# A change to a kernel

A Trainium2 kernel in raw Bass. Each change is traced through the code before it is run; then its result is given, and at the end why.

## The inputs

From the reference program:

~~~python
D_MODEL = 1024
BATCH = 1
SEQ = 256
DEPTH = 2
DEC_BATCH = 1
DEC_SEQ = 1024
PAST_LEN = 128
HEAD_DIM = 64
D_MIX = D_MODEL
ATT_WIDTH = D_MIX // 4
ATT_HEADS = ATT_WIDTH // HEAD_DIM
ATT_KV_HEADS = ATT_HEADS // 2
ATT_GROUP = ATT_HEADS // ATT_KV_HEADS
WINDOW = 128
BLOCK = 128
REL_BUCKETS = 32
REL_MAX_DIST = 128
SSD_WIDTH = D_MIX // 2
SSD_HEADS = SSD_WIDTH // HEAD_DIM
SSD_STATE = 64
SSD_GROUPS = 2
SSD_CONV = 5
SSD_CHUNK = 128
SSD_CONV_DIM = SSD_WIDTH + 2 * SSD_GROUPS * SSD_STATE
MLSTM_WIDTH = D_MIX // 4
MLSTM_HEADS = MLSTM_WIDTH // HEAD_DIM
MLSTM_CHUNK = 128
N_EXPERTS = 16
EC_CAPACITY = 2
EXPERT_FF = D_MODEL // 2
RMS_EPS = 1e-6
IN_SPLITS = (ATT_WIDTH, ATT_KV_HEADS * HEAD_DIM, ATT_KV_HEADS * HEAD_DIM,
             SSD_WIDTH, SSD_CONV_DIM, 2 * SSD_HEADS,
             MLSTM_WIDTH, MLSTM_WIDTH, MLSTM_WIDTH, MLSTM_WIDTH, 2 * MLSTM_HEADS, 2 * MLSTM_HEADS)
D_IN = sum(IN_SPLITS)
kernel_name = 'hybrid_bidir_attn_ssd_mlstm_ec_moe'
~~~

The reference program's inputs, by name, type and shape:

~~~text
x_prompt: float32 [1, 256, 1024]
x_sample: float32 [1, 1024, 1024]
mix_norm: float32 [2, 1024]
w_in: float32 [2, 1024, 2848]
attn_q_norm: float32 [2, 64]
attn_k_norm: float32 [2, 64]
attn_sink: float32 [2, 4]
rel_bias: float32 [32, 4]
ssd_conv_w: float32 [2, 5, 768]
ssd_conv_b: float32 [2, 768]
ssd_dt_bias: float32 [2, 2, 8]
ssd_a_log: float32 [2, 2, 8]
ssd_d: float32 [2, 8]
ssd_norm: float32 [2, 512]
mlstm_i_bias: float32 [2, 2, 4]
mlstm_f_bias: float32 [2, 2, 4]
mlstm_norm: float32 [2, 256]
w_out: float32 [2, 1024, 1024]
ffn_norm: float32 [2, 1024]
router: float32 [2, 1024, 16]
w_gate: float32 [2, 16, 1024, 512]
w_up: float32 [2, 16, 1024, 512]
w_down: float32 [2, 16, 512, 1024]
~~~

## The kernel

This version passes the check below. Parts that the changes do not touch are left out, as marked.

~~~python
import concourse.bass as bass
from concourse import mybir
from contextlib import ExitStack
import numpy as np
DEPTH, D = 2, 1024
SEQS = (256, 1024)
T = sum(SEQS)
P = 128
NC = T // P
NP = SEQS[0] // P
KD = D // P
HD = 64
SH, MH, AH = 8, 4, 4
# ... lines 14 to 19 left out
NEG = -1e30
# ... lines 21 to 30 left out
SLICES = [("xbc", 1024), ("xbc", 1280), ("xbc", 1536), ("z", 512), ("z", 768), ("qk", 1808), ("qk", 2064),
          ("v", 2320), ("o", 2576), ("att", 0), ("att", 256)]
GROUPS = [(0, 512), (512, 512), (1024, 256)]
UNITS = []
# ... lines 35 to 40 left out
U_XBC, U_Z, U_QK, U_VO, U_ATT = 0, 18, 38, 50, 70
# ... lines 42 to 56 left out
STEPS = [i for i in range(NC) if has_next(i)]
# ... lines 58 to 67 left out
def program(nc, wi, wo, wga, wup, wdn, par, cst, onehot, xp, xs_in, yp, ys, btab, h2p, h2s, flip):
# ... lines 69 to 72 left out
    with ctx:
# ... lines 74 to 76 left out
        MID = sb("MID", 2 * NC * 512 + 2 * 1284 + 2 * NC * 256 + 5120 + NC * 516)
        RING = sb("RING", 2 * KD * 256)
        SCR = sb("SCR", 4096)
        TMP = sb("TMP", 1536)
        cstt = sb("cstt", NCST)
        part = sb("part", NPAR)
        bias = sb("bias", AH * 384)
        small = sb("small", 1980)
        idxs = sb("idxs", E, U32)
        idxg = sb("idxg", NQ, U32)
        idxp = sb("idxp", E, U32)
# ... lines 88 to 93 stand in the diff
            o += n
            return MID[:, o - n:o]
# ... lines 96 to 104 left out
        qk_at = o
        QK = take(5120).rearrange("p (f t) -> p f t", f=4)
# ... lines 107 to 112 stand in the diff
        PREVM = MID[:, pv_at:pv_at + 2 * NC * 130].rearrange("p (d c h e) -> p d c h e", d=2, c=NC, h=2)
        QT = MID[:, bc_at:bc_at + 2 * T].rearrange("p (j t) -> p j t", j=2)
        WO = MID[:, pv_at:pv_at + KD * D].rearrange("p (k n) -> p k n", k=KD)
# ... lines 116 to 121 left out
        DM = SCR[:, :].rearrange("p (b d n) -> p b d n", b=2, d=2)
# ... lines 123 to 126 left out
        DMM = SCR[:, 0:2048].rearrange("p (b d h t) -> p b d h t", b=2, d=2, h=MH)
        KT = RING[:, 0:T]
        PSC = [SCR[:, 1536 * b:1536 * (b + 1)].rearrange("p (h k) -> p h k", h=AH) for b in range(2)]
        ident, tri = cstt[:, 0:P], [cstt[:, P:2 * P], cstt[:, 2 * P:3 * P]]
        ones1 = cstt[:, 3 * P:3 * P + 1]
        bia = bias[:, :].rearrange("p (h k) -> p h k", h=AH)
        EW = [MID[:, j * 12288:(j + 1) * 12288] for j in range(2)]
# ... lines 134 to 166 left out
        def tiny(n, parts=P):
            nonlocal small_at
            small_at += n
            return small[0:parts, small_at - n:small_at]
# ... lines 171 to 186 left out
        AL = per(tiny(NC * 24), 12)
        CS = per(tiny(NC * 24), 12)
        ECS = per(tiny(NC * 24), 12)
        WS = per(tiny(NC * 16), 8)
        DECG = per(tiny(NC * 8), 4)
        U = per(tiny(NC * 8), 4)
        MCOL = per(tiny(NC * 8), 4)
        SC = per(tiny(NC * 8), 4)
        EML = per(tiny(NC * 8), 4)
        WM = per(tiny(NC * 8), 4)
        SOLD = tiny(NC * 4).rearrange("p (d c n) -> p d c n", d=2, c=NC)
        NEGA = tiny(16)
        MPREV = tiny(2 * NC, 4).rearrange("p (d c) -> p d c", d=2)
# ... lines 200 to 206 stand in the diff
        assert small_at <= 1980, small_at
        def sem(name):
# ... lines 209 to 212 left out
        def layer_sem(name):
            layer_sems.append(sem(name))
            return layer_sems[-1]
# ... lines 216 to 239 left out
        xbc_made = layer_sem("xbc_made")
        xs_kept = layer_sem("xs_kept")
# ... lines 242 to 248 stand in the diff
        xsd_made = layer_sem("xsd_made")
        y_squared = layer_sem("y_squared")
# ... lines 251 to 260 stand in the diff
        a_squared = layer_sem("a_squared")
        a_rooted = layer_sem("a_rooted")
# ... lines 263 to 271 left out
        act_chain = layer_sem("act_chain")
# ... lines 273 to 293 left out
        md_exp = layer_sem("md_exp")
# ... lines 295 to 307 left out
        dve_chain = layer_sem("dve_chain")
# ... lines 309 to 314 left out
        urow_made = layer_sem("urow_made")
        rows_read = layer_sem("rows_read")
        rows_made = layer_sem("rows_made")
# ... lines 318 to 324 stand in the diff
        kt_turned = layer_sem("kt_turned")
# ... lines 326 to 332 stand in the diff
        a_turned = layer_sem("a_turned")
        a_normed = layer_sem("a_normed")
# ... lines 335 to 353 left out
        with nc.Block() as block:
            @block.sync
            def _(sp):
                sp.dma_start(cstt[:, :], cst[:, :]).then_inc(setup, 16)
                sp.dma_start(SCR[0:33, 0:NREL + AH], onehot[:, :]).then_inc(setup, 16)
                sp.dma_start(HT[:, 0:P], flip[:, :]).then_inc(setup, 16)
                sp.dma_start(yp[:, :], xp[:, :]).then_inc(x_copied[0], 16)
                sp.wait_ge(setup, 50)
                sp.dma_start(btab[:, 0:NREL], SCR[0:AH, 1024:1024 + NREL]).then_inc(setup, 16)
                sp.dma_start(ys[0:256, :], xs_in[0:256, :]).then_inc(x_copied[1], 16)
                sp.wait_ge(setup, 66)
                sp.dma_start(HT[:, P:P + AH * 384].rearrange("p (h k) -> p h k", h=AH),
                             bass.AP(tensor=btab.tensor, offset=0, ap=[[1, P], [512, AH], [1, 384]])).then_inc(setup, 16)
                for j in range(1, SEQS[1] // 256):
                    rows = slice(256 * j, 256 * (j + 1))
                    sp.dma_start(ys[rows, :], xs_in[rows, :]).then_inc(x_copied[1 + j], 16)
                sp.wait_ge(setup, 82)
# ... lines 371 to 387 left out
            def link(ins, to=own):
                n[to.num] = n.get(to.num, 0) + 1
                ins.then_inc(to, 1)
                eng.wait_ge(to, n[to.num])
# ... lines 392 to 394 left out
        with nc.Fori(0, DEPTH) as layer:
          with nc.Block() as block:
            @block.sync
            def _(sp):
                def load_parameters():
                    sp.dma_start(part[:, :], par[bass.ds(layer * P, P), :]).then_inc(par_loaded, 16)
# ... lines 401 to 408 left out
                def ring_load(i):
                    if i >= 2:
                        sp.wait_ge(slice_used, i - 1)
                    c0 = SLICES[i][1]
                    sp.dma_start(ring[i % 2], wi[bass.ds(layer * D, D), c0:c0 + 256]
                                 .rearrange("(k p) n -> p k n", p=P)).then_inc([ring_loaded0, ring_loaded1][i % 2], 16)
                def expert_load(e):
                    if e >= 2:
                        sp.wait_ge(gu_made, KF * (e - 1))
                    for dst, src in ((EG, wga), (EU, wup)):
                        sp.dma_start(dst[e % 2], src[bass.ds(layer * (E * D) + e * D, D), :]
                                     .rearrange("(k p) n -> p k n", p=P)).then_inc([ew_loaded0, ew_loaded1][e % 2], 16)
                    if e >= 2:
                        sp.wait_ge(down_part, 3 * (e - 1))
                    sp.dma_start(ED[e % 2], wdn[bass.ds(layer * (E * FF) + e * FF, FF), :]
                                 .rearrange("(k p) n -> p k n", p=P)).then_inc([ed_loaded0, ed_loaded1][e % 2], 16)
                for c in range(NC):
                    if c >= 4:
                        sp.wait_ge(ht_made, 2 * (c - 3))
                    if c % 2 == 0:
                        sp.wait_ge(x_copied[c // 2], 16)
                    sp.dma_start(XN[c % 4], x_rows(c)).then_inc(x_loaded[c % 4], 16)
                    if c == 1:
# ... lines 432 to 439 stand in the diff
                for c in range(2):
                    sp.dma_start(XO[c], x_rows(ORDER[c])).then_inc([xo_loaded0, xo_loaded1][c], 16)
                for c in range(NC):
                    sp.wait_ge(op_added, 2 * c + 2)
                    sp.dma_start(x_rows(ORDER[c]), XO[c % 2]).then_inc(x_stored[c % 2], 16)
                    sp.wait_ge(n2_scaled, c + 1)
                    sp.dma_start(h2_rows(ORDER[c]), H2[c % 2]).then_inc(h2_stored[c % 2], 16)
                    if c + 2 < NC:
                        sp.wait_ge(x_stored[c % 2], 16 * (c // 2 + 1))
                        sp.dma_start(XO[c % 2], x_rows(ORDER[c + 2])).then_inc([xo_loaded0, xo_loaded1][c % 2], 16)
                    if c == NC - 2:
                        sp.wait_ge(yt_made, 2 * NC)
                        expert_load(0)
                sp.wait_ge(op_made, 2 * NC)
# ... lines 454 to 456 left out
            def _(pool):
# ... lines 458 to 474 left out
                for n, i in enumerate(STEPS):
                    if n >= 2:
                        pool.wait_ge(state_made, n - 1)
                    for d in range(2):
                        c = scan_chunk(d, i)
                        link(pool.tensor_tensor(DXS[:, n % 2, d, :].rearrange("p (h e) -> p h e", h=SH),
# ... lines 481 to 487 stand in the diff
                                            pattern=[[0, SH], [sgn, P]], channel_multiplier=-sgn), d_masked)
                ssd_mask(0, 0)
                ssd_mask(0, 1)
                for c in range(NC + 1):
# ... lines 492 to 497 stand in the diff
                    if c >= 1:
                        pool.wait_ge(y_squared, c)
# ... lines 500 to 502 left out
                        ssd_mask(c + 1, 1)
# ... lines 504 to 513 stand in the diff
                    rroot(QKS[:, c, :], QKS[:, c, :], 6, 1.0 / HD, EPS, a_rooted)
                ml_mask(0, 0)
                ml_mask(0, 1)
                for c in range(NC + 1):
# ... lines 518 to 520 left out
                    if c >= 1:
                        pool.wait_ge(h_summed, c)
                        rroot(rsb, ssb, MH, 4.0 / HD, 4 * EPS, h_rooted)
                    if c >= 1:
                        attn_root(c - 1)
                for c in range(QK_FIRST, NC):
                    pool.wait_ge(a_turned, c - 1)
                    n = QKN[c % 2]
                    link(pool.tensor_tensor(n[:, 0:256].rearrange("p (j g e) -> p g j e", j=2, g=2),
                                            Z[:, c, 0:256].rearrange("p (g j e) -> p g j e", j=2, g=2),
                                            QKS[:, c, 0:4].rearrange("p (g j) -> p g j", g=2).unsqueeze(3).to_broadcast([P, 2, 2, HD]),
                                            ALU.mult))
                    link(pool.tensor_tensor(n[:, 256:384].rearrange("p (h e) -> p h e", h=2),
                                            Z[:, c, 256:384].rearrange("p (h e) -> p h e", h=2),
                                            QKS[:, c, 4:6].unsqueeze(2).to_broadcast([P, 2, HD]), ALU.mult), a_normed_late)
# ... lines 536 to 571 left out
            def _(act):
# ... lines 573 to 583 left out
                link(act.activation(NEGA, pr("alog"), ACT.Exp), softplus_exp)
                act.wait_ge(softplus_in, 1)
                link(act.activation(SPE, SPE, ACT.Exp, scale=-1.0), softplus_exp)
                def evac(u):
                    sl, kind, f, g = UNITS[u]
                    act.wait_ge(proj_made, u + 1)
                    src = ps[:, u % 2, :]
                    if kind == "xbc":
# ... lines 592 to 596 left out
                        if g == 0:
                            link(act.copy(RAW[f % 2][:, 2:258], src[:, 0:256]))
                            link(act.copy(RAW[f % 2][:, 260:516], src[:, 256:512]), proj_read)
                        else:
                            link(act.copy(RAW[f % 2][:, t0 + 4:t0 + 4 + n], src[:, 0:n]), proj_read)
                    elif kind == "z":
                        if u == U_Z:
                            act.wait_ge(wm_ready, 1)
                        link(act.copy(Z[:, g, f * 256:(f + 1) * 256], src[:, 0:256]), proj_read)
                    elif kind == "qk":
# ... lines 607 to 612 stand in the diff
                    else:
                        link(act.copy(Z[:, g, f * 256:(f + 1) * 256], src[:, 0:256]), proj_read)
                def conv_tanh(f):
# ... lines 616 to 619 left out
                    link(act.activation(XF[f % 2][:, 0:1282], ACC[f % 2][:, 0:1282], ACT.Tanh, scale=0.5), tanh_done)
# ... lines 621 to 633 left out
                link(act.activation(ECS, CS, ACT.Exp))
                link(act.activation(TMC, TMC, ACT.Exp))
# ... lines 636 to 647 left out
                link(act.activation(SC, DRC, ACT.Exp, scale=-1.0))
                link(act.activation(EML, BM, ACT.Exp, scale=-1.0), m_exps)
# ... lines 650 to 654 left out
                link(act.activation(WM, WMX, ACT.Exp), wm_ready)
# ... lines 656 to 664 left out
                for j, (c0, n) in enumerate(((0, 4), (4, 4), (8, 2))):
                    act.wait_ge(b_turned, j + 1)
                    link(act.copy(BT[:, c0:c0 + n, :], ps[:, 2 + j % 2, 0:n * P].rearrange("p (c n) -> p c n", c=n)), b_kept)
                for n in range(len(STEPS)):
# ... lines 669 to 675 stand in the diff
                evac(U_QK - 1)
                ssd_exp(0, 1)
                for c in range(NC + 1):
# ... lines 679 to 682 left out
                    if c < NC:
                        link(act.activation(TMP[:, 1024:1536], Z[:, c, :], ACT.Tanh, scale=0.5), z_tanh)
# ... lines 685 to 687 left out
                    if c < NC:
                        if c + 1 < NC:
                            ssd_exp(c + 1, 0)
                        evac(U_QK + 3 * c)
                        evac(U_QK + 3 * c + 1)
                        if c + 1 < NC:
                            ssd_exp(c + 1, 1)
                        evac(U_QK + 3 * c + 2)
                evac(U_ATT - 2)
# ... lines 697 to 707 stand in the diff
                    if c + 1 < NC:
                        ml_exp(c + 1, 0)
                    if c >= 2:
                        act.wait_ge(h_done, c - 1)
                    link(act.activation(OTH[c % 2], O[:, c, :], ACT.Tanh, scale=0.5), o_tanh)
# ... lines 713 to 715 left out
                def attn_exps(c):
# ... lines 717 to 720 left out
                    for h in range(AH):
                        v = PSC[c % 2][:, h, 0:nk * P]
                        link(act.activation(v, v, ACT.Exp, bias=ANMX[c % 2][:, h:h + 1], accum_out=ADEN[c % 2][:, h:h + 1]))
                    link(act.activation(AESK[c % 2], AESK[c % 2], ACT.Exp), sink_exp)
# ... lines 725 to 763 left out
            def _(dve):
                link = counter(dve, dve_chain)
                def tt(out, a, b, op, to=dve_chain):
                    link(dve.tensor_tensor(out, a, b, op), to)
# ... lines 768 to 774 left out
                def wide(a, n):
                    return a.unsqueeze(2).to_broadcast([a.shape[0], a.shape[1], n])
                def quarter(b):
                    return ps[:, b, :].rearrange("p (k t) -> p k t", k=4)
# ... lines 779 to 836 left out
                link(dve.tensor_copy(CS, ps[:, 5, 0:240].rearrange("p (c d n) -> p c d n", c=NC, d=2)))
                link(dve.tensor_copy(TOT, ps[:, 6, 0:240].rearrange("p (c d n) -> p c d n", c=NC, d=2)))
                tt(TMC, TOT[:, :, :, 0:8], CS[:, :, :, 0:8], ALU.subtract)
                for d in range(2):
                    tt(U[:, :, d, :], G[:, :, 16 + 4 * d:20 + 4 * d], CS[:, :, d, 8:12], ALU.subtract,
                       cs_read if d == 1 else dve_chain)
                conv(1)
                silu(0)
# ... lines 845 to 854 stand in the diff
                link(dve.tensor_copy(GROW, ps[0:4, 4, 256:276].rearrange("p (d c) -> p d c", d=2)), rows_read)
                for d in range(2):
                    for i in range(NC):
                        c = scan_chunk(d, i)
                        u, m = UROW[:, d, c * P:(c + 1) * P], MROW[:, d, c * P:(c + 1) * P]
                        if i in (0, NP):
                            link(dve.memset(MPREV[:, d, c:c + 1], NEG))
# ... lines 862 to 867 left out
                for d in range(2):
                    tt(UROW[:, d, :].rearrange("p (c t) -> p c t", c=NC), MROW[:, d, :].rearrange("p (c t) -> p c t", c=NC),
                       MPREV[:, d, :].unsqueeze(2).to_broadcast([4, NC, P]), ALU.subtract, rows_made)
# ... lines 871 to 873 left out
                link(dve.tensor_copy(MCOL, ps[:, 5, 0:80].rearrange("p (c d n) -> p c d n", c=NC, d=2)), mcol_kept)
                link(dve.tensor_copy(DRC, ps[:, 5, 80:160].rearrange("p (c d n) -> p c d n", c=NC, d=2)))
                tt(BM, MCOL, CS[:, :, :, 8:12], ALU.add, mcol_read)
# ... lines 877 to 879 left out
                tt(WMX, U, ps[:, 6, 0:80].rearrange("p (c d n) -> p c d n", c=NC, d=2), ALU.subtract, wm_diff)
# ... lines 881 to 890 left out
                for n, i in enumerate(STEPS):
                    dve.wait_ge(state_made, n + 1)
                    for d in range(2):
                        c, cn = scan_chunk(d, i), scan_chunk(d, i + 1)
                        tt(TMP[:, 0:256].rearrange("p (h e) -> p h e", h=4), PREV[:, d, c, :].rearrange("p (h e) -> p h e", h=4),
                           wide(DECG[:, c, d, :], HD), ALU.mult)
                        tt(PREV[:, d, cn, :], ps[:, 4, 256 * d:256 * d + 256], TMP[:, 0:256], ALU.add,
                           state_kept if d == 1 else dve_chain)
# ... lines 899 to 910 stand in the diff
                        dve.wait_ge(d_exp, 2 * c + d + 1)
                        cb = ps[:, 4, 0:256].rearrange("p (g t) -> p g t", g=2)
                        for g in range(2):
                            v = DM[:, c % 2, d, g * 512:(g + 1) * 512].rearrange("p (h t) -> p h t", h=4)
                            tt(v, v, cb[:, g, :].unsqueeze(1).to_broadcast([P, 4, P]), ALU.mult, w_made)
                def ssd_output(c):
                    dve.wait_ge(y_made, c + 1)
# ... lines 918 to 921 left out
                    for d in range(2):
                        tt(t.rearrange("p (g h e) -> p g h e", g=2, h=4),
                           ps[:, 6:8, 256 * d:256 * d + 256].rearrange("p g (h e) -> p g h e", h=4),
                           ECS[:, c, d, 0:8].rearrange("p (g h) -> p g h", g=2).unsqueeze(3).to_broadcast([P, 2, 4, HD]), ALU.mult, y_read if d == 1 else dve_chain)
# ... lines 926 to 941 left out
                def weigh_keys(n):
# ... lines 943 to 945 left out
                    for d in range(2):
                        c = scan_chunk(d, STEPS[n])
                        tt(heads(WK[n % 2][:, 256 * d:256 * d + 256], 4), heads(ps[:, 4 + 2 * (n % 2), 256 * d:256 * d + 256], 4),
                           wide(WM[:, c, d, :], HD), ALU.mult, wk_made)
                weigh_keys(0)
                for n, i in enumerate(STEPS):
                    if n + 1 < len(STEPS):
                        weigh_keys(n + 1)
                    dve.wait_ge(mstate_made, n + 1)
                    for d in range(2):
                        c, cn = scan_chunk(d, i), scan_chunk(d, i + 1)
                        tmp = TMP[:, 1024:1154].rearrange("p (h e) -> p h e", h=2)
# ... lines 958 to 968 stand in the diff
                        dve.wait_ge(md_exp, 2 * c + d + 1)
                        tt(DMM[:, c % 2, d], DMM[:, c % 2, d], quarter(2), ALU.mult, mw_made)
# ... lines 971 to 973 left out
                def ml_read(c):
                    dve.wait_ge(nd_made, c + 1)
                    for d in range(2):
                        tt(t4.rearrange("p (j q) e -> p q j e", q=2),
                           ps[:, 4:8:3, 130 * d:130 * d + 130].rearrange("p q (j e) -> p q j e", j=2),
                           SC[:, c, d, :].rearrange("p (j q) -> p q j", q=2).unsqueeze(3).to_broadcast([P, 2, 2, 65]), ALU.mult)
                        tt(nd[d], heads(ps[:, 5 + d, 0:260], 4), t4, ALU.add, nd_read)
                def ml_output(c):
# ... lines 982 to 987 left out
                    for d in range(2):
                        tt(hd if d else hs, nd[d][:, :, 0:HD], wide(rec[:, 4 * d:4 * d + 4], HD), ALU.mult)
# ... lines 990 to 1001 left out
                def attn_norm(c):
# ... lines 1003 to 1006 left out
                    tt(n[:, 0:256].rearrange("p (j g e) -> p g j e", j=2, g=2),
                       Z[:, c, 0:256].rearrange("p (g j e) -> p g j e", j=2, g=2),
                       QKS[:, c, 0:4].rearrange("p (g j) -> p g j", g=2).unsqueeze(3).to_broadcast([P, 2, 2, HD]), ALU.mult)
                    tt(heads(n[:, 256:384], 2), heads(Z[:, c, 256:384], 2), wide(QKS[:, c, 4:6], HD), ALU.mult, a_normed)
# ... lines 1011 to 1016 left out
                def attn_shift(c):
# ... lines 1018 to 1024 left out
                    tt(v, ps[:, 2:6, 0:nk * P], bia[:, :, b0:b0 + nk * P], ALU.add, s_read)
                    link(dve.tensor_reduce(out=m, in_=v, axis=AX, op=ALU.max))
# ... lines 1027 to 1046 stand in the diff
                        attn_norm(c - 4)
                    if c + 1 < NC:
# ... lines 1049 to 1061 left out
                def attn_output(c):
# ... lines 1063 to 1067 left out
                    tt(heads(Z[:, c, 0:256], 4), heads(ps[:, c % 2, 0:256], 4), wide(r, HD), ALU.mult, a_done)
# ... lines 1069 to 1193 left out
            def _(pe):
                fence = counter(pe, pe_fence)
                def mm(out, a, b, start=True, stop=True):
                    return pe.matmul(out, a, b, start=start, stop=stop)
# ... lines 1198 to 1227 left out
                def unit(u):
                    sl, kind, f, g = UNITS[u]
                    pe.wait_ge([ring_loaded0, ring_loaded1][sl % 2], 16 * (sl // 2 + 1))
                    if u >= 2:
                        pe.wait_ge(proj_read, u - 1)
                    for k in range(KD):
                        if kind in ("xbc", "qk"):
                            t0, n = GROUPS[g]
                            last = mm(ps[:, u % 2, 0:n], ring[sl % 2][:, k, (f % 2) * P:(f % 2 + 1) * P], hT[:, k, t0:t0 + n],
                                      k == 0, k == KD - 1)
                        else:
                            last = mm(ps[:, u % 2, 0:256], hT[:, k, g * P:(g + 1) * P], ring[sl % 2][:, k, :], k == 0, k == KD - 1)
                    last.then_inc(proj_made, 1)
                    if u in LAST_UNIT:
                        pe.wait_ge(proj_made, u + 1)
                        pe.sem_inc(slice_used, 1)
                def turn_xs(f):
                    pe.wait_ge(xbc_made, f + 1)
                    for j, (c0, n) in enumerate(((0, 4), (4, 4), (8, 2))):
                        if f or j == 2:
                            pe.wait_ge(xs_kept, 3 * f + (1 if j == 2 else 0))
                        for c in range(c0, c0 + n):
                            last = pe.transpose(ps[:, 2 + j % 2, (c - c0) * P:(c - c0 + 1) * P],
                                                XF[f % 2][:, tcol(c):tcol(c) + P], ident)
                        last.then_inc(xs_turned, 1)
                pe.wait_ge(gate_rows_kept, NC)
                for u in range(0, 6):
                    unit(u)
                pe.wait_ge(al_made, 2)
                csp = ps[:, 5, 0:240].rearrange("p (c d n) -> p c d n", c=NC, d=2)
                for d in range(2):
                    mm(csp[:, :, d, :], tri[d], AL[:, :, d, :])
                last = mm(ps[:, 6, 0:240], ones1.to_broadcast([P, P]), AL)
                last.then_inc(cs_made, 1)
                for u in range(6, 9):
                    unit(u)
                pe.wait_ge(cs_read, 1)
# ... lines 1265 to 1270 stand in the diff
                last.then_inc(urow_made, 1)
                unit(9)
                pe.wait_ge(rows_read, 1)
                turn_xs(0)
                for u in range(10, 12):
                    unit(u)
                pe.wait_ge(rows_made, 2)
                for d in range(2):
                    for c in range(NC):
                        for row, at in ((MROW, 0), (UROW, 80)):
                            last = mm(ps[:, 5, at + c * 8 + d * 4:at + c * 8 + d * 4 + 4], row[:, d, c * P:(c + 1) * P], ident[0:4, 0:4])
                last.then_inc(mcol_made, 1)
                turn_xs(1)
                for u in range(12, 15):
                    unit(u)
# ... lines 1286 to 1289 left out
                for d in range(2):
                    at = ident[:, last_of(d):last_of(d) + 1]
                    mm(mlp[:, :, d, :], at.to_broadcast([P, P]), MCOL[:, :, d, :])
                    for q in range(2):
                        last = mm(sop[64 * q:64 * q + 64, d], at.to_broadcast([P, HD]),
# ... lines 1295 to 1297 left out
                for u in range(15, 18):
                    unit(u)
                turn_xs(3)
                for u in range(U_Z, U_Z + Z_AHEAD):
                    unit(u)
                pe.wait_ge(xbc_made, 5)
                pe.wait_ge(xs_kept, 12)
                for j, (c0, n) in enumerate(((0, 4), (4, 4), (8, 2))):
                    if j == 2:
                        pe.wait_ge(b_kept, 1)
                    for c in range(c0, c0 + n):
                        last = pe.transpose(ps[:, 2 + j % 2, (c - c0) * P:(c - c0 + 1) * P], BC[:, 0, tcol(c):tcol(c) + P], ident)
                    last.then_inc(b_turned, 1)
                pe.wait_ge(b_kept, 3)
                for n, i in enumerate(STEPS):
                    for u in z_units(n):
                        unit(u)
                    pe.wait_ge(dxs_made, 2 * n + 2)
                    if n >= 1:
                        pe.wait_ge(state_kept, n)
                    for d in range(2):
                        for g in range(2):
# ... lines 1320 to 1332 stand in the diff
                        pe.wait_ge(w_made, 4 * c)
                    fence(mm(ps[:, 4, 0:P], BC[0:64, 0, t:t + P], BC[0:64, 1, t:t + P]))
                    mm(ps[:, 4, P:2 * P], BC[64:P, 0, t:t + P], BC[64:P, 1, t:t + P]).then_inc(cb_made, 1)
                def ssd_sum(c):
# ... lines 1337 to 1340 left out
                    for h in range(SH):
                        for d in range(2):
                            mm(ps[:, 5, h * HD:(h + 1) * HD], DM[:, c % 2, d, h * P:(h + 1) * P], XS[:, c, h * HD:(h + 1) * HD],
                               d == 0, d == 1)
                    for d in range(2):
                        for g in range(2):
# ... lines 1347 to 1366 stand in the diff
                unit(U_ATT - 2)
                unit(U_ATT - 1)
# ... lines 1369 to 1371 left out
                def turn_keys(n):
                    if n >= 2:
                        pe.wait_ge(wk_made, 2 * (n - 1))
                    for d in range(2):
                        c = scan_chunk(d, STEPS[n])
                        for q in range(2):
                            last = pe.transpose(ps[:, 4 + 2 * (n % 2), 256 * d + q * P:256 * d + (q + 1) * P],
                                                QK[:, 2 + q, c * P:(c + 1) * P], ident)
                    last.then_inc(kt_turned, 1)
                turn_keys(0)
                unit(U_ATT)
                for n, i in enumerate(STEPS):
                    if n + 1 < len(STEPS):
                        turn_keys(n + 1)
                    unit(U_ATT + 1 + n)
# ... lines 1387 to 1389 left out
                    for d in range(2):
                        c = scan_chunk(d, i)
                        for h in range(MH):
                            q = h % 2
                            last = mm(ps[64 * q:64 * q + 64, 5 + 2 * (n % 2), 256 * d + 65 * (h // 2):256 * d + 65 * (h // 2) + 65],
                                      WK[n % 2][:, 256 * d + HD * h:256 * d + HD * (h + 1)], V[:, c, h, :])
                    last.then_inc(mstate_made, 1)
# ... lines 1397 to 1411 stand in the diff
                    for h in (0, 2, 1, 3):
                        if h == 1:
                            fence(last)
                        b = 64 * (h % 2)
                        last = mm(ps[:, 2, h * P:(h + 1) * P], QK[b:b + 64, 2 + h // 2, c * P:(c + 1) * P],
                                  QK[b:b + 64, h // 2, c * P:(c + 1) * P])
                    last.then_inc(st_made, 1)
                def ml_sum(c):
# ... lines 1420 to 1422 left out
                    for d in range(2):
                        for h in range(MH):
                            mm(ps[:, 5 + d, 65 * h:65 * h + 65], DMM[:, c % 2, d, h, :], V[:, c, h, :])
                    for h in (0, 2, 1, 3):
                        b = 64 * (h % 2)
                        for d in range(2):
# ... lines 1429 to 1443 stand in the diff
                    if c < QK_FIRST:
                        pe.wait_ge(a_normed, c + 1)
# ... lines 1446 to 1451 left out
                    for j in range(3):
                        last = pe.transpose(ps[:, (c + 1) % 2, j * P:(j + 1) * P], QKN[c % 2][:, j * P:(j + 1) * P], ident)
                    last.then_inc(a_turned, 1)
                def scores(c):
# ... lines 1456 to 1459 left out
                    for h in range(AH):
                        g, j = h // 2, h % 2
                        last = mm(ps[:, 2 + h, 0:nk * P], QT[64 * g:64 * g + 64, j, c * P:(c + 1) * P],
# ... lines 1463 to 1661 left out
    arrays.update(flip=np.ascontiguousarray(np.eye(P, dtype=np.float32)[::-1]), par=parameters(x), cst=cst, onehot=np.concatenate([hot, table], axis=1),
                  x_prompt=np.ascontiguousarray(x["x_prompt"][0]), x_sample=np.ascontiguousarray(x["x_sample"][0]))
# ... lines 1664 to 1675 left out
~~~

## The check

Each version is built for the chip and then run in the instruction-level simulator with its race detector on. The run must end, and the outputs must be finite and agree with the reference within bounds. A version can fail by a data race, a semaphore race, a deadlock, NaN or inf, wrong values, a read of memory that it has not written, or a refusal by the build. The simulator fills memory that was never written with NaN and refuses most reads of bytes that still belong to an earlier tile.

## Change 1, to the kernel above

~~~diff
--- before.py
+++ after.py
@@ -88,6 +88,8 @@
         idxus = sb("idxus", CAPS, U32, 2 * E)
         idxup = sb("idxup", CAPP, U32, E)
         ps = ctx.enter_context(nc.psum_tensor("ps", [P, 8, 512], F32))
+        csr = nc.dram_tensor("cs_rows", (24 * NC, P), F32, kind="Internal").ap()
+        mrr = nc.dram_tensor("m_rows", (8 * NC, P), F32, kind="Internal").ap()
         o = 0
         def take(n):
             nonlocal o
@@ -107,6 +109,7 @@
         VO = take(NC * 516)
         V = VO[:, 0:NC * 260].rearrange("p (c h e) -> p c h e", c=NC, h=MH)
         O = VO[:, NC * 260:NC * 516].rearrange("p (c n) -> p c n", c=NC)
+        CSROW = MID[0:12 * NC, qk_at + 2568:qk_at + 2568 + 2 * P].rearrange("p (j t) -> p j t", j=2)
         XF = [MID[:, qk_at + 1284 * j:qk_at + 1284 * (j + 1)] for j in range(2)]
         UROW = VO[0:4, 0:2 * T].rearrange("p (d t) -> p d t", d=2)
         MROW = VO[0:4, 2 * T:4 * T].rearrange("p (d t) -> p d t", d=2)
@@ -200,7 +203,6 @@
         GROW = tiny(2 * NC, 4).rearrange("p (d c) -> p d c", d=2)
         ss, rs = tiny(NC), tiny(NC)
         ssb, rsb, halfn, den, rec, mx = (tiny(8) for _ in range(6))
-        MR = tiny(P, 8 * NC)
         AMX, AESK, ANMX, ADEN = ([tiny(AH) for _ in range(2)] for _ in range(4))
         gts, gtp = tiny(E), tiny(E)
         dslice = tiny(1)
@@ -242,7 +244,12 @@
         ws_made = layer_sem("ws_made")
         state_made = layer_sem("state_made")
         dxs_made = layer_sem("dxs_made")
-        csb_read = layer_sem("csb_read")
+        csrow_made = layer_sem("csrow_made")
+        csrow_stored = layer_sem("csrow_stored")
+        mrow_stored = layer_sem("mrow_stored")
+        cs_loaded = [layer_sem(f"cs_loaded{j}") for j in range(2)]
+        m_loaded = [layer_sem(f"m_loaded{j}") for j in range(2)]
+        d_shifted = layer_sem("d_shifted")
         d_masked = layer_sem("d_masked")
         y_gated = layer_sem("y_gated")
         y_read = layer_sem("y_read")
@@ -251,10 +258,7 @@
         y_rooted = layer_sem("y_rooted")
         mcol_made = layer_sem("mcol_made")
         v_ones = layer_sem("v_ones")
-        mb_read = layer_sem("mb_read")
         st_made = layer_sem("st_made")
-        mrow_made = layer_sem("mrow_made")
-        mrow_kept = layer_sem("mrow_kept")
         md_masked = layer_sem("md_masked")
         h_summed = layer_sem("h_summed")
         h_rooted = layer_sem("h_rooted")
@@ -318,7 +322,6 @@
         mcol_kept = layer_sem("mcol_kept")
         mlast_made = layer_sem("mlast_made")
         state_kept = layer_sem("state_kept")
-        csb_made = layer_sem("csb_made")
         y_made = layer_sem("y_made")
         cb_made = layer_sem("cb_made")
         w_made = layer_sem("w_made")
@@ -326,7 +329,6 @@
         mstate_made = layer_sem("mstate_made")
         wk_made = layer_sem("wk_made")
         mstate_kept = layer_sem("mstate_kept")
-        mb_made = layer_sem("mb_made")
         nd_made = layer_sem("nd_made")
         mw_made = layer_sem("mw_made")
         nd_read = layer_sem("nd_read")
@@ -432,8 +434,36 @@
                         load_parameters()
                     if c in (3, 5):
                         ring_load(c // 2 - 1)
-                for i in range(2, len(SLICES)):
+                ring_load(2)
+                sp.wait_ge(csrow_made, 1)
+                sp.dma_start(csr.rearrange("(j r) t -> r j t", j=2), CSROW).then_inc(csrow_stored, 16)
+                sp.wait_ge(rows_made, 2)
+                for d in range(2):
+                    sp.dma_start(mrr.rearrange("(c d h) t -> d h c t", c=NC, d=2)[d],
+                                 MROW[:, d, :].rearrange("p (c t) -> p c t", c=NC)).then_inc(mrow_stored, 16)
+                for i in range(3, 7):
                     ring_load(i)
+                def cs_load(c):
+                    if c >= 2:
+                        sp.wait_ge(y_made, c - 1)
+                    sp.dma_start(DM[:, c % 2],
+                                 bass.AP(tensor=csr.tensor, offset=c * 24 * P, ap=[[0, P], [12 * P, 2], [1, 8 * P]])).then_inc(cs_loaded[c % 2], 16)
+                def m_load(c):
+                    if c >= 2:
+                        sp.wait_ge(nd_made, c - 1)
+                    sp.dma_start(DMM[:, c % 2].rearrange("p d h t -> p (d h t)"),
+                                 bass.AP(tensor=mrr.tensor, offset=c * 8 * P, ap=[[0, P], [1, 8 * P]])).then_inc(m_loaded[c % 2], 16)
+                sp.wait_ge(csrow_stored, 16)
+                sp.wait_ge(state_made, len(STEPS))
+                for c in range(NC):
+                    cs_load(c)
+                    if c in (2, 4, 8):
+                        ring_load({2: 7, 4: 8, 8: 9}[c])
+                ring_load(10)
+                sp.wait_ge(mrow_stored, 32)
+                sp.wait_ge(y_made, NC)
+                for c in range(NC):
+                    m_load(c)
                 sp.wait_ge(nd_made, NC)
                 sp.dma_start(WO, wo[bass.ds(layer * D, D), :].rearrange("(k p) n -> p k n", p=P)).then_inc(wo_loaded, 16)
                 sp.wait_ge(slice_used, len(SLICES))
@@ -481,7 +511,8 @@
                                                 XS[:, c, :].rearrange("p (h e) -> p h e", h=SH),
                                                 WS[:, c, d, :].unsqueeze(2).to_broadcast([P, SH, HD]), ALU.mult), dxs_made)
                 def ssd_mask(c, d):
-                    pool.wait_ge(csb_read, 2 * c + d + 1)
+                    if d == 0:
+                        pool.wait_ge(cs_loaded[c % 2], 16 * (c // 2 + 1))
                     v = DM[:, c % 2, d, :].rearrange("p (h t) -> p h t", h=SH)
                     sgn = 1 if d == 0 else -1
                     link(pool.affine_select(out=v, in_=v, compare_op=ALU.is_ge, fill=NEG, base=0,
@@ -492,6 +523,8 @@
                     if c < NC:
                         if c >= 1:
                             pool.wait_ge(y_gated, c)
+                        else:
+                            pool.wait_ge(state_kept, len(STEPS))
                         link(pool.tensor_tensor(TMP[:, 0:512].rearrange("p (h e) -> p h e", h=SH),
                                                 XS[:, c, :].rearrange("p (h e) -> p h e", h=SH),
                                                 pr("dskip").unsqueeze(2).to_broadcast([P, SH, HD]), ALU.mult), xsd_made)
@@ -504,10 +537,11 @@
                 pool.wait_ge(mcol_made, 1)
                 link(pool.memset(V[:, :, :, HD:HD + 1], 1.0), v_ones)
                 def ml_mask(c, d):
-                    pool.wait_ge(mb_read, 2 * c + d + 1)
+                    if d == 0:
+                        pool.wait_ge(m_loaded[c % 2], 16 * (c // 2 + 1))
                     v = DMM[:, c % 2, d]
                     sgn = 1 if d == 0 else -1
-                    link(pool.affine_select(out=v, in_=v, compare_op=ALU.is_ge, fill=NEG, base=0,
+                    link(pool.affine_select(out=v, in_=v, compare_op=ALU.is_ge, fill=-NEG, base=0,
                                             pattern=[[0, MH], [sgn, P]], channel_multiplier=-sgn), md_masked)
                 def attn_root(c):
                     pool.wait_ge(a_squared, c + 1)
@@ -607,6 +641,8 @@
                         t0, n = GROUPS[g]
                         link(act.mul(QK[:, f, t0:t0 + n], src[:, 0:n], 1.0 if f < 2 else HD ** -0.5), proj_read)
                     elif kind == "v":
+                        if u == U_VO:
+                            act.wait_ge(mrow_stored, 32)
                         link(act.copy(V[:, g, :, 0:HD], src[:, 0:256].rearrange("p (h e) -> p h e", h=MH)), proj_read)
                     elif kind == "o":
                         link(act.copy(O[:, g, :], src[:, 0:256]), proj_read)
@@ -669,7 +705,7 @@
                     for u in z_units(n):
                         evac(u)
                 def ssd_exp(c, d):
-                    act.wait_ge(d_masked, 2 * c + d + 1)
+                    act.wait_ge(d_shifted, 2 * c + d + 1)
                     link(act.activation(DM[:, c % 2, d, :], DM[:, c % 2, d, :], ACT.Exp), d_exp)
                 evac(U_QK - 2)
                 ssd_exp(0, 0)
@@ -697,11 +733,11 @@
                 evac(U_ATT - 1)
                 for i in range(NC):
                     evac(U_ATT + i)
-                act.wait_ge(mrow_made, 1)
-                link(act.copy(MR, ps[0:8 * NC, 3, 0:P]), mrow_kept)
                 def ml_exp(c, d):
                     act.wait_ge(md_masked, 2 * c + d + 1)
-                    link(act.activation(DMM[:, c % 2, d], DMM[:, c % 2, d], ACT.Exp), md_exp)
+                    for h in range(MH):
+                        v = DMM[:, c % 2, d, h, :]
+                        link(act.activation(v, v, ACT.Exp, bias=U[:, c, d, h:h + 1], scale=-1.0), md_exp if h == MH - 1 else act_chain)
                 ml_exp(0, 0)
                 ml_exp(0, 1)
                 for c in range(NC):
@@ -845,10 +881,11 @@
                 dve.wait_ge(state_exps, 2)
                 for d in range(2):
                     tt(WS[:, :, d, :], TMC[:, :, d, :], SPV[:, :, 8 * d:8 * d + 8], ALU.mult, ws_made if d == 1 else dve_chain)
+                dve.wait_ge(urow_made, 1)
+                link(dve.tensor_copy(CSROW, ps[0:12 * NC, 7, 256:512].rearrange("p (j t) -> p j t", j=2)), csrow_made)
                 dve.wait_ge(ln_done, 1)
                 for d in range(2):
                     tt(CS[:, :, d, 0:8], CS[:, :, d, 0:8], LND[:, :, 8 * d:8 * d + 8], ALU.subtract)
-                dve.wait_ge(urow_made, 1)
                 for d in range(2):
                     for j, (t0, n) in enumerate(GROUPS):
                         link(dve.tensor_copy(UROW[:, d, t0:t0 + n], ps[0:4, 2 + 3 * d + j, 0:n]))
@@ -899,12 +936,9 @@
                 def heads(a, h=SH):
                     return a.rearrange("p (h e) -> p h e", h=h)
                 def ssd_exponents(c, d):
-                    dve.wait_ge(csb_made, 2 * c + d + 1)
-                    if c >= 2:
-                        dve.wait_ge(y_made, c - 1)
-                    tt(DM[:, c % 2, d, :].rearrange("p (h t) -> p h t", h=SH),
-                       ps[:, 2:4, :].rearrange("p b (h t) -> p (b h) t", h=4),
-                       wide(CS[:, c, d, 0:8], P), ALU.subtract, csb_read)
+                    dve.wait_ge(d_masked, 2 * c + d + 1)
+                    v = DM[:, c % 2, d, :].rearrange("p (h t) -> p h t", h=SH)
+                    tt(v, v, wide(CS[:, c, d, 0:8], P), ALU.subtract, d_shifted)
                 def ssd_weights(c):
                     dve.wait_ge(cb_made, c + 1)
                     for d in range(2):
@@ -958,11 +992,6 @@
                         tt(tmp, PREVM[:, d, c], wide(SOLD[:, d, c, :], 65), ALU.mult)
                         tt(PREVM[:, d, cn], ps[:, 5 + 2 * (n % 2), 256 * d:256 * d + 130].rearrange("p (h e) -> p h e", h=2),
                            tmp, ALU.add, mstate_kept)
-                def ml_exponents(c, d):
-                    dve.wait_ge(mb_made, 2 * c + d + 1)
-                    if c >= 2:
-                        dve.wait_ge(nd_made, c - 1)
-                    tt(DMM[:, c % 2, d], wide(U[:, c, d, :], P), quarter(3), ALU.subtract, mb_read)
                 def ml_weights(c):
                     dve.wait_ge(st_made, c + 1)
                     for d in range(2):
@@ -1027,20 +1056,14 @@
                     tt(m, m, pr("sink"), ALU.max)
                     tt(e, pr("sink"), m, ALU.subtract)
                     ts(n, m, -1.0, None, ALU.mult, to=s_shift)
-                ml_exponents(0, 0)
-                ml_exponents(0, 1)
                 ml_weights(0)
                 for c in range(NC):
                     if c >= 1:
                         ml_read(c - 1)
-                    if c + 1 < NC:
-                        ml_exponents(c + 1, 0)
                     if c >= 2:
                         ml_gate(c - 2)
                     if c >= 1:
                         ml_output(c - 1)
-                    if c + 1 < NC:
-                        ml_exponents(c + 1, 1)
                     if c >= 1:
                         attn_square(c - 1)
                     if c in (4, 5):
@@ -1265,6 +1288,9 @@
                 for d in range(2):
                     for c in range(NC):
                         pe.transpose(ps[0:4, 2 + 3 * d + c // 4, (c % 4) * P:(c % 4 + 1) * P], U[:, c, d, :], ident)
+                for j in range(2):
+                    pe.transpose(ps[0:12 * NC, 7, 256 + P * j:256 + P * (j + 1)],
+                                 CS[:, 5 * j:5 * j + 5].rearrange("p c d n -> p (c d n)"), ident)
                 for d in range(2):
                     for c in range(NC):
                         last = mm(ps[0:4, 4, 256 + d * NC + c:257 + d * NC + c], AL[:, c, d, 8:12], ones1)
@@ -1320,13 +1346,6 @@
                             last = mm(ps[64 * g:64 * g + 64, 4, 256 * d:256 * d + 256], BT[:, scan_chunk(d, i), 64 * g:64 * g + 64],
                                       DXS[:, n % 2, d, 256 * g:256 * g + 256])
                     last.then_inc(state_made, 1)
-                def ssd_cumulative(c, d):
-                    if 2 * c + d >= 1:
-                        pe.wait_ge(csb_read, 2 * c + d)
-                    for h in range(SH):
-                        last = mm(ps[:, 2 + h // 4, (h % 4) * P:(h % 4 + 1) * P],
-                                  AL[:, c, d, h:h + 1].to_broadcast([P, P]), tri[d])
-                    last.then_inc(csb_made, 1)
                 def ssd_products(c):
                     t = tcol(c)
                     if c >= 1:
@@ -1347,20 +1366,13 @@
                             last = mm(ps[:, 6 + g, 256 * d:256 * d + 256], BC[64 * g:64 * g + 64, 1, t:t + P],
                                       PREV[64 * g:64 * g + 64, d, c, :])
                     last.then_inc(y_made, 1)
-                ssd_cumulative(0, 0)
                 unit(U_QK - 2)
-                ssd_cumulative(0, 1)
                 unit(U_QK - 1)
                 pe.wait_ge(state_kept, len(STEPS))
                 ssd_products(0)
                 for c in range(NC):
-                    if c + 1 < NC:
-                        ssd_cumulative(c + 1, 0)
-                    unit(U_QK + 3 * c)
-                    unit(U_QK + 3 * c + 1)
-                    if c + 1 < NC:
-                        ssd_cumulative(c + 1, 1)
-                    unit(U_QK + 3 * c + 2)
+                    for u in range(U_QK + 3 * c, U_QK + 3 * c + 3):
+                        unit(u)
                     if c + 1 < NC:
                         ssd_products(c + 1)
                     ssd_sum(c)
@@ -1397,15 +1409,6 @@
                 for u in range(U_ATT + 1 + len(STEPS), U_ATT + NC):
                     unit(u)
                 pe.wait_ge(mstate_kept, 2 * len(STEPS))
-                pe.transpose(ps[0:8 * NC, 3, 0:P], MCOL.rearrange("p c d n -> p (c d n)"), ident).then_inc(mrow_made, 1)
-                pe.wait_ge(mrow_kept, 1)
-                def ml_rows(c, d):
-                    if 2 * c + d >= 1:
-                        pe.wait_ge(mb_read, 2 * c + d)
-                    for h in range(MH):
-                        r = 8 * c + 4 * d + h
-                        last = mm(ps[:, 3, h * P:(h + 1) * P], ident[0:8 * NC, r:r + 1].to_broadcast([8 * NC, P]), MR)
-                    last.then_inc(mb_made, 1)
                 def ml_products(c):
                     if c >= 1:
                         pe.wait_ge(mw_made, 2 * c)
@@ -1429,15 +1432,10 @@
                             last = mm(ps[:, 4 + 3 * (h % 2), 130 * d + 65 * (h // 2):130 * d + 65 * (h // 2) + 65],
                                       QK[b:b + 64, h // 2, c * P:(c + 1) * P], PREVM[b:b + 64, d, c, h // 2, :])
                     last.then_inc(nd_made, 1)
-                ml_rows(0, 0)
                 ml_products(0)
-                ml_rows(0, 1)
-                for c in range(NC):
-                    if c + 1 < NC:
-                        ml_rows(c + 1, 0)
+                for c in range(NC):
                     unit(U_ATT + NC + c)
                     if c + 1 < NC:
-                        ml_rows(c + 1, 1)
                         ml_products(c + 1)
                     ml_sum(c)
                 def turn_qk(c):
~~~

### Trace

1. Diff in order:
- DRAM `csr` (240,128) and `mrr` (80,128) are added.
- `CSROW` is a view of MID at `qk_at+2568`, 256 columns on 120 partitions. `MR` goes.
- `csb_*`, `mb_*`, `mrow_made` and `mrow_kept` go. `csrow_made`, `csrow_stored`, `mrow_stored`, `cs_loaded`, `m_loaded` and `d_shifted` come.
- SP stores rows to DRAM and broadcasts them back into `DM` and `DMM` (SCR), with the ring loads interleaved.
- Pool masks straight after each load, and gains a `state_kept` wait. The mLSTM fill becomes +1e30.
- ACT waits `mrow_stored` at `U_VO`, `d_shifted` in `ssd_exp`, and does four exps per direction with bias `U`, scale -1.
- DVE copies bank 7 to `CSROW`, subtracts `CS` in place, and loses `ml_exponents`.
- PE gains two transposes into bank 7 and loses the cumulative and row matmuls.

2. Transposes. `CS[:, 5*j:5*j+5]` is 5*24 = 120 columns, so the output is [120,128] at bank 7, columns 256 to 511. The `U` transposes reach bank 7 only for d=1, c=8,9, at columns 0 to 255, so they are disjoint. These transposes accumulate nothing, so cleared bits do no harm. DVE reads after `urow_made`; PE goes on past `rows_read`, which DVE increments after the `CSROW` copy. Is CS still the plain cumulative sum? The `LND` subtraction now follows `wait_ge(urow_made, 1)`, so PE reads the earlier values. That closes it.

3. Row numbering. In `"(j r) t -> r j t"`, row 120j+r equals 24c+12d+n. The load starts at c*24*P with steps 12*P by 2 and 1 by 8*P: heads 0 to 7 of each d, matching `DM[:, c%2]` of [128,2,1024]. For `mrr`, row 8c+4d+h is written from partition h and read as 1024 contiguous values in d,h,t order, matching DMM. MROW is the source from which `MCOL` was transposed, so the values are those of the old MR.

4. Arithmetic. SSD: row value or -1e30, minus CS with the log folded in, then exp: the old exponent, with zero where masked. mLSTM: exp(U - M), masked exp(U - 1e30) = 0. The ScalarE page gives func(scale*in+bias), and a [128,1] bias is legal. Both signs agree with the removed formulas.

5. Does anything overwrite MROW while its DMA reads? MROW is VO columns 2560 to 5119; V ends at 2600. ACT writes V first at unit 50, behind `act.wait_ge(mrow_stored, 32)`. Pool's ones touch column 2340+195+64 = 2599, inside MROW, yet Pool waits only `mcol_made` there. That memset follows Pool's SSD loop, whose last trip waits `y_squared` 10. Chunk 9's gate needs `z_tanh` for c=9, and ACT issues that after evac(50) in trip 4. The chain from `mrow_stored` reaches Pool, so this place is ordered.

6. CSROW lies in QK f=2. Its first overwrite is a qk evacuation, unit 44. SP waits `csrow_stored` 16 before cs_load(0), and ACT evacuates unit 37 only after `ssd_exp(0, 0)`, which needs that load. The region starts where XF[1] ends (2568). Other early views of it are left out.

7. SCR reuse for DM. cs_load(0) and cs_load(1) wait `state_made` 8. STEPS has 8 entries (1+7), and the eighth state needs `state_kept` 7, so DVE is already in its state loop, past the printed convolution work. cs_load(c) for c>=2 waits `y_made` c-1, which is ssd_sum(c-2) completed: c=2 waits 1, c=9 waits 8. The `cs_loaded` targets are 16,16,32,...,80, one DMA in flight per slot. The DMA page requires the full 16 and separate semaphores per slot, which holds. `mrow_stored` is awaited at 32, both DMAs.

8. Can SP starve the ring? Slices end at units 5,11,17,27,37,43,49,59,69,79,89. ring_load(6) waits `slice_used` 5, unit 37, which needs evac(35) only: before any mask. After cs_load(2), ring_load(7) waits 6, unit 43, in PE trip 1; it needs evac(41), after exp(2,0), whose load is already issued. After cs_load(4), ring_load(8) waits unit 49, trip 3, needing evac(47) behind exp(4,0): issued. After cs_load(8), ring_load(9) waits unit 59, which needs evac(57). cs_load(9) waits `y_made` 8, trip 7, units up to 61, needing evac(59) behind exp(8,0): issued. ring_load(10) waits unit 69, fine. Slice 7 is first used at unit 50, trip 4; slice 8 at unit 60, trip 7. No cycle.

9. New engine order: Pool mask, then DVE subtract, then ACT exp. Pool masks c+1 after `y_squared` c, which is chunk c-1 gated. DVE now blocks on that mask. If DVE's loop put `ssd_exponents(c+1, 0)` ahead of the output of c-1, a cycle would form. PE forces it only before output(c): unit 40+3c needs evac(38+3c), behind exp(c+1,0). A loop with `ssd_exponents(c+1, 0)` after the output of c-1 and before output(c) is consistent and has no cycle. The DVE loop is left out, so this stays open.

10. mLSTM side. m_load(0) waits `y_made` 10, so DM is dead. m_load(c) waits `nd_made` c-1, so DMM of c-2 is read. Pool masks c+1, ACT exps, DVE weights after `md_exp`; DVE's `ml_exponents` is no longer upstream of the mask. The removed `mrow_made` wait also told ACT that `mstate_kept` was 16. ACT now may write `OTH[0]`, and SP may write SCR 0 to 2047, while DVE's mstate loop runs with `WK` and TMP 1024 to 1153. Do they alias? The definitions of WK and OTH are left out; the printed lines show no overlap.

11. TMP in SSD: Pool's first xsd write now waits `state_kept` 8, replacing the lost order after DVE's TMP[0:256]. ACT's z_tanh follows `d_shifted`, later than the state loop.

12. DRAM across layers: the broadcasts are awaited by Pool before use and the stores by SP and ACT; the Block end separates layers. Bank 3 loses its writers; bank 2 products follow `mstate_kept`.

13. Nothing printed fails. The riskiest new access is the MROW store against the V writes, closed by `act.wait_ge(mrow_stored, 32)` and the chain to Pool. The remaining doubt is unseen aliasing in step 10 and the unseen DVE order in step 9. The forecast is a pass.

Verdict before the run: it passes the check (chance of passing: 64 in 100).

### Result

The version passed the check. It also gave the right result on a Trainium2 chip.

## Why change 1 passed

A near version failed with a data race:

~~~text
RaceCondition: Single-core race (core 0)
WRITE(TMP) without proper synchronization with prior op READ(TMP) which is DVE instruction #196, but this WRITE is only synchronized with DVE instructions through #192.
Prior Instruction I-3375 : DVE TensorTensor wait:S[dve_chain]>=131 out=[dt.float32@MID_set+15880:[[28208, 128], [1, 256]]] in=[dt.float32@ps_set+2304:[[4096, 128], [1, 256]], dt.float32@TMP_set:[[1536, 128], [1, 256]]] op=AluOpType.add  update:S[state_kept]++1
[cut]
~~~

From that version to this one:

~~~diff
--- before.py
+++ after.py
@@ -524,4 +524,6 @@
                         if c >= 1:
                             pool.wait_ge(y_gated, c)
+                        else:
+                            pool.wait_ge(state_kept, len(STEPS))
                         link(pool.tensor_tensor(TMP[:, 0:512].rearrange("p (h e) -> p h e", h=SH),
                                                 XS[:, c, :].rearrange("p (h e) -> p h e", h=SH),
~~~

The weakest place is `TMP[:, 0:512]`. In the old kernel Pool's first mask waited on `csb_read`. DVE incremented that after its state loop, so Pool's `xsd_made` write came after DVE's last use of `TMP[:, 0:256]`.

The change removes `csb_read`. The mask now waits on `cs_loaded`, whose DMA follows `sp.wait_ge(state_made, len(STEPS))`. State 8 on PE needs only `state_kept` 7, so that chain covers seven state steps, not the eighth.

The eighth step is four DVE instructions, a multiply and an add for each `d`. The near version's message shows this gap: the read is DVE #196, the add that updates `state_kept`, and the write is ordered only through #192. The two differ by exactly four. The writing instruction is not named; it is likely Pool's c = 0 `tensor_tensor` into `TMP[:, 0:512]`, the statement that the added wait guards.

The line `pool.wait_ge(state_kept, len(STEPS))` under `else` waits for 8 and restores the order. Later trips have `pool.wait_ge(y_gated, c)`. The rule comes from the code and the message: a wait covers only what its chain has completed.

The trace in hindsight. The forecast was right. Step 11 decides it: the first xsd write "now waits `state_kept` 8, replacing the lost order". Step 13 instead ranks the `MROW` store riskiest.

Step 12 is false in "Bank 3 loses its writers". `turn_xs`, the B transposes and `scores` (`2 + h`, h = 1) still write it.

Steps 9 and 10 rested on left-out lines. The pass shows no deadlock from the DVE order, and the simulator reported no race from `WK` or `OTH`.

To carry over. When a change replaces a semaphore that also ordered reuse of a scratch buffer, count how far the replacement chain reaches on the old reader's engine: `state_made` 8 proves only `state_kept` 7, which leaves the last step unordered.
